# A change to a kernel

A Trainium2 kernel in Tile. Each change is traced through the code before it is run; then its result is given, and at the end why.

## The inputs

From the reference program:

~~~python
D_MODEL = 2048
BATCH = 1
SEQ = 256
DEPTH = 1
DEC_BATCH = 1
DEC_SEQ = 32
PAST_LEN = 128
CHUNK = 64
CONV_WIDTH = 3
D_CONV = D_MODEL
N_CONV_GROUPS = 32
N_RET_HEADS = 8
RET_DK = D_MODEL // 16
RET_DV = D_MODEL // 8
D_RET_QK = N_RET_HEADS * RET_DK
D_RET_V = N_RET_HEADS * RET_DV
D_BRANCH = D_MODEL
ROPE_BASE = 10000.0
EPS = 1e-6
IN_SIZES = (D_CONV, D_CONV, D_CONV, D_CONV, D_RET_QK, D_RET_QK, D_RET_V, D_RET_V, D_MODEL, D_MODEL)
D_IN_TOTAL = sum(IN_SIZES)
SPLIT_POINTS = tuple(int(s) for s in np.cumsum(IN_SIZES)[:-1])
kernel_name = "hybrid_stream_conv_retention_step"
_drawn_inputs = setup_inputs
def setup_inputs(seed: int = 0) -> dict:
    key = jax.random.key(seed)
    ks = jax.random.split(key, 16)
    f32 = jnp.float32
    nrm = lambda k, shape, s: jax.random.normal(k, shape, f32) * s
    return {
        "x_prompt": nrm(ks[0], (BATCH, SEQ, D_MODEL), 1.0),
        "x_sample": nrm(ks[1], (DEC_BATCH, DEC_SEQ, D_MODEL), 1.0),
        "c_prompt": nrm(ks[2], (BATCH, D_MODEL), 1.0),
        "c_sample": nrm(ks[3], (DEC_BATCH, D_MODEL), 1.0),
        "state_conv": nrm(ks[4], (DEPTH, DEC_BATCH, CONV_WIDTH - 1, D_CONV), 1.0),
        "state_ret": nrm(ks[5], (DEPTH, DEC_BATCH, N_RET_HEADS, RET_DK, RET_DV), 1.0),
        "ada_w": nrm(ks[6], (DEPTH, D_MODEL, 3 * D_MODEL), 0.5 * D_MODEL ** -0.5),
        "ada_b": nrm(ks[7], (DEPTH, 3 * D_MODEL), 0.01),
        "norm_pre": 1.0 + nrm(ks[8], (DEPTH, D_MODEL), 0.02),
        "norm_post": 1.0 + nrm(ks[9], (DEPTH, D_MODEL), 0.02),
        "w_in": nrm(ks[10], (DEPTH, D_MODEL, D_IN_TOTAL), D_MODEL ** -0.5),
        "conv_w": nrm(ks[11], (DEPTH, CONV_WIDTH, D_CONV), CONV_WIDTH ** -0.5),
        "conv_b": nrm(ks[12], (DEPTH, D_CONV), 0.01),
        "w_branch": nrm(ks[13], (DEPTH, 2, D_BRANCH, D_MODEL), D_BRANCH ** -0.5),
        "w_out": nrm(ks[14], (DEPTH, D_MODEL, D_MODEL), D_MODEL ** -0.5),
    }
def setup_inputs(seed=0):
    import zlib
    import numpy as np
    out = dict(_drawn_inputs(seed))
    spreads = {}
    factors = {'norm_post': 8.0, 'conv_b': 8.0}
    for name, (base, spread) in spreads.items():
        noise = np.random.default_rng([zlib.crc32(name.encode()), seed]).standard_normal(out[name].shape)
        drawn = base * np.exp(spread * noise) if base else spread * noise
        out[name] = __import__('jax').numpy.asarray(drawn.astype(out[name].dtype))
    for name, factor in factors.items():
        out[name] = (out[name] * factor).astype(out[name].dtype)
    return out
~~~

## The kernel

This version passes the check below.

~~~python
from contextlib import ExitStack
import numpy as np
import concourse.bass as bass
import concourse.tile as tile
from concourse import mybir
from concourse.masks import make_identity
from concourse._compat import with_exitstack
F32 = mybir.dt.float32
F32R = mybir.dt.float32r
AF = mybir.ActivationFunctionType
ALU = mybir.AluOpType
PSUM = bass.MemoryType.PSUM
P = 128
D = 2048
NK = D // P
TP = 256
TS = 32
T = TP + TS
PAST = 128
CHUNK = 64
NH = 8
DK = 128
DV = 256
EPS = 1e-6
WC = 256
KH = 8
NQ = D // WC
RAW = 4
PARTS = 4
MORE_RAW, MORE_PARTS = 1, 2
PIECE = 1024
GROUPS = ((0, 4), (4, 8), (8, 12), (12, 16))
STEPS = [sum(2 * min(4, b - k) + 1 for k in range(a, b, 4)) for a, b in GROUPS]
R_SC, R_CW, R_CB, R_GP, R_AB = 0, 2, 5, 6, 7
NR = 8
O_B, O_CG, O_U, O_ZC = 0, D, 2 * D, 3 * D
O_Q = 4 * D
O_K = O_Q + NH * DK
O_V = O_K + NH * DK
O_ZR = O_V + NH * DV
O_MA = O_ZR + NH * DV
O_MB = O_MA + D
FIRST = (O_Q, O_K, O_V, O_V + 2 * WC)
PB = dict(v=2, kd=1, pr=1, state=1, qs=1)
FV = 2 * (len(FIRST) - 2)
DC = TP + P + TS
def tables():
    f = np.float32
    pos = np.concatenate([np.arange(TP), PAST + np.arange(TS)]).astype(f)
    inv = (10000.0 ** (-np.arange(0, DK, 2, dtype=f).astype(np.float64) / DK)).astype(f)
    ang = (pos[None, :] * inv[:, None]).astype(f).astype(np.float64)
    cos = np.concatenate([np.cos(ang), np.cos(ang)], 0)
    sin = np.concatenate([-np.sin(ang), np.sin(ang)], 0)
    rope = np.stack([cos, sin], 1).astype(f)
    lg = np.log(1.0 - 2.0 ** (-5.0 - np.arange(NH))).astype(f)
    def dec(n):
        return np.exp((lg.reshape((NH,) + (1,) * np.ndim(n)) * np.asarray(n, f)[None]).astype(np.float64))
    j = np.arange(TP)[:, None]
    i = np.arange(TP)[None, :]
    full = dec(np.abs(j - i)) * (j // CHUNK <= i // CHUNK)
    d = np.zeros((P, NH, DC), f)
    d[:, :, :TP] = full[:, :P, :].transpose(1, 0, 2)
    d[:, :, TP:TP + P] = full[:, P:, P:].transpose(1, 0, 2)
    k = np.arange(TS)
    d[:TS, :, TP + P:] = dec(np.abs(k[:, None] - k[None, :])).transpose(1, 0, 2)
    kd = np.ones((P, NH, 3), f)
    kd[:, :, 0] = dec(TP - 1.0 - np.arange(P)).T
    kd[:, :, 1] = dec(TP - 1.0 - P - np.arange(P)).T
    kd[:TS, :, 2] = dec(TS - 1.0 - k).T
    qd = np.broadcast_to(dec(k + 1.0)[None], (P, NH, TS)).astype(f)
    d, kd = (np.float32(DK ** -0.5) * a for a in (d, kd))
    blk = [float(x) for x in dec(np.float32(TS))]
    return np.ascontiguousarray(rope), d, kd, np.ascontiguousarray(qd), blk
@with_exitstack
def hybrid_step(ctx: ExitStack, tc, x_prompt, x_sample, c_prompt, c_sample, state_conv, state_ret,
                ada_w, ada_b, norm_pre, norm_post, w_in, conv_w, conv_b, w_branch, w_out,
                rope_t, dec_t, kdec_t, qdec_t, blk,
                y_prompt, y_sample, nc_prompt, nr_prompt, nc_sample, nr_sample):
    nc = tc.nc
    V, A, G = nc.vector, nc.scalar, nc.gpsimd
    const = ctx.enter_context(tc.tile_pool(name="const", bufs=1))
    wp = ctx.enter_context(tc.tile_pool(name="wp", bufs=2))
    big = ctx.enter_context(tc.tile_pool(name="big", bufs=1))
    tmp = ctx.enter_context(tc.tile_pool(name="tmp", bufs=2))
    acc = ctx.enter_context(tc.tile_pool(name="acc", bufs=4, space=PSUM))
    aux = ctx.enter_context(tc.tile_pool(name="aux", bufs=4, space=PSUM))
    def aux_tile():
        return aux.tile([P, 512], F32, name="aux", tag="aux")
    def acc_tile():
        return acc.tile([P, 512], F32, name="acc", tag="acc")
    def split(src, hi, lo):
        A.copy(out=hi, in_=src)
        V.tensor_tensor(out=lo, in0=src, in1=hi.bitcast(F32), op=ALU.subtract)
    turn, tails, more, count = [0], [], [], {}
    def buffer(tag, size, dtype, bufs, extra):
        n = count[tag] = count.get(tag, -1) + 1
        pool = more[0] if more and n % (bufs + extra) >= bufs else wp
        return pool.tile([P, size], dtype, name=tag, tag=tag, bufs=bufs if pool is wp else extra)
    def weights(w, k0, n, col, width):
        raw = buffer("raw", KH * WC, F32, RAW, MORE_RAW)
        v = raw[:, :n * width].rearrange("p (k c) -> p k c", k=n)
        nc.sync.dma_start(out=v, in_=w[k0 * P:(k0 + n) * P, col:col + width].rearrange("(k p) c -> p k c", p=P))
        return v
    def split_weights(raw):
        n, width = raw.shape[1:]
        m = min(n, PIECE // width)
        for k in range(0, n, m):
            m = min(m, n - k)
            hi = buffer("whi", PIECE, F32R, PARTS, MORE_PARTS)
            lo = buffer("wlo", PIECE, F32R, PARTS, MORE_PARTS)
            hi, lo = (t[:, :m * width].rearrange("p (k c) -> p k c", k=m) for t in (hi, lo))
            split(raw[:, k:k + m], hi, lo)
            yield k, hi, lo
    def accumulate(ps, hi, lo, f, k0, xh, xl, first, last):
        n = hi.shape[1]
        fs = slice(f * P, (f + 1) * P)
        for k in range(n):
            nc.tensor.matmul(ps, hi[:, k, fs], xh[:, k0 + k, :], start=first and k == 0, stop=False)
            nc.tensor.matmul(ps, hi[:, k, fs], xl[:, k0 + k, :], start=False, stop=False)
        for k in range(n):
            nc.tensor.matmul(ps, lo[:, k, fs], xh[:, k0 + k, :], start=False, stop=last and k == n - 1)
    later = iter(())
    def product(w, col, xh, xl):
        out = [acc_tile(), acc_tile()]
        for half in range(2):
            for k, hi, lo in split_weights(weights(w, half * KH, KH, col, WC)):
                kt = half * KH + k
                for f in range(2):
                    accumulate(out[f][:, :T], hi, lo, f, kt, xh, xl, kt == 0, kt + hi.shape[1] == NK)
            if half == 0 and tails:
                tails.pop(0)()
            turn[0] += 1
            if turn[0] % 2 == 0:
                next(later, None)
        return [o[:, :T] for o in out]
    ident = const.tile([P, P], F32, name="ident")
    make_identity(nc, ident)
    neghalf = const.tile([P, 3], F32, name="neghalf")
    V.memset(neghalf, -0.5)
    ones32 = const.tile([P, P], F32, name="ones32")
    V.memset(ones32, 1.0)
    ones = const.tile([P, P], F32R, name="ones")
    V.tensor_copy(ones, ones32)
    def rstd_of(ss, n, width):
        m = tmp.tile([P, 3], F32, name="ms", tag="ms")
        V.tensor_scalar(out=m[:, :width], in0=ss, scalar1=1.0 / n, scalar2=EPS, op0=ALU.mult, op1=ALU.add)
        r = tmp.tile([P, 3], F32, name="rstd", tag="rstd")
        G.tensor_tensor(out=r[:, :width], in0=m[:, :width], in1=neghalf[:, :width], op=ALU.pow)
        return r
    vecs = const.tile([P, NR, NK], F32, name="vecs")
    hh = big.tile([P, NK, T], F32R, name="hh", tag="hh")
    hl = big.tile([P, NK, T], F32R, name="hl", tag="hl")
    cs = const.tile([P, NK, 12], F32R, name="cs")
    sc = const.tile([P, NK, 2], F32, name="sc")
    early = ExitStack()
    fpool = early.enter_context(tc.tile_pool(name="firsts", bufs=1, side="right", reuse_waits="tile"))
    firsts = fpool.tile([P, 4 * len(FIRST), T], F32, name="firsts")
    rows_of = (P, P, TS)
    with tc.tile_pool(name="start", bufs=1, reuse_waits="tile") as st:
        more.append(st)
        A.preload_act_table(AF.Sigmoid)
        def rows(t, r, v, n):
            nc.sync.dma_start(out=t[r * NK:(r + n) * NK], in_=v.rearrange("(k p) -> k p", p=P))
        crows = st.tile([3 * NK, P], F32, name="crows")
        rows(crows, 0, c_prompt[0], 1)
        rows(crows, 1, c_sample[0], 1)
        rows(crows, 2, ada_b[0, D:2 * D], 1)
        x = st.tile([P, 3, D], F32, name="x")
        nc.sync.dma_start(out=x[:, 0, :], in_=x_prompt[0, 0:P])
        vrows = st.tile([NR * NK, P], F32, name="vrows")
        rows(vrows, R_SC, state_conv[0, 0].rearrange("r d -> (r d)"), 2)
        rows(vrows, R_CW, conv_w[0].rearrange("r d -> (r d)"), 3)
        rows(vrows, R_CB, conv_b[0], 1)
        rows(vrows, R_GP, norm_pre[0], 1)
        rows(vrows, R_AB, ada_b[0, 0:D], 1)
        nc.sync.dma_start(out=x[:, 1, :], in_=x_prompt[0, P:TP])
        nc.sync.dma_start(out=x[:TS, 2, :], in_=x_sample[0])
        vp = aux_tile()
        nc.tensor.transpose(out=vp[:, :3 * NK], in_=crows, identity=ident[:3 * NK, :3 * NK])
        cv = vp[:, :2 * NK].rearrange("p (b k) -> p k b", b=2)
        sg = st.tile([P, NK, 2], F32, name="sg")
        A.activation(sg, cv, AF.Sigmoid)
        V.tensor_tensor(out=sc, in0=cv, in1=sg, op=ALU.mult)
        V.memset(cs.bitcast(F32), 0.0)
        split(sc, cs[:, :, 4:6], cs[:, :, 6:8])
        ab1 = st.tile([P, NK], F32, name="ab1")
        V.tensor_scalar(out=ab1, in0=vp[:, 2 * NK:3 * NK], scalar1=1.0, scalar2=None, op0=ALU.add)
        xT = st.tile([P, NK, T], F32, name="xT")
        def load_x():
            vp = aux_tile()
            nc.tensor.transpose(out=vp[:, :NR * NK], in_=vrows, identity=ident)
            V.tensor_copy(vecs, vp[:, :NR * NK].rearrange("p (r k) -> p r k", r=NR))
        def norm_x():
            ss = st.tile([P, 3], F32, name="ss")
            V.memset(ss, 1.0)
            for g in range(3):
                n = rows_of[g]
                junk = xT.rearrange("p k t -> p (k t)")[:, g * T:g * T + D]
                A.activation(junk[:n], x[:n, g, :], AF.Square, accum_out=ss[:n, g:g + 1])
            rx = rstd_of(ss, D, 3)
            for g in range(3):
                n = rows_of[g]
                V.tensor_scalar(out=x[:n, g, :], in0=x[:n, g, :], scalar1=rx[:n, g:g + 1], scalar2=None, op0=ALU.mult)
        def turn_x(k):
            px = aux_tile()
            for g in range(3):
                n = rows_of[g]
                nc.tensor.transpose(out=px[:, g * P:g * P + n], in_=x[:n, g, k * P:(k + 1) * P], identity=ident[:n, :n])
            (A.copy if k % 2 else V.tensor_copy)(out=xT[:, k, :], in_=px[:, :T])
        def modulation(ka, n):
            pm = aux_tile()
            width = n * P
            step = KH * WC // width
            for part in range(2):
                rows_at = slice(4 - 4 * part, 12 - 4 * part)
                for k0 in range(0, NK, step):
                    for kb, hi, lo in split_weights(weights(ada_w[0], k0, step, (1 - part) * D + ka * P, width)):
                        for k in range(hi.shape[1]):
                            kt = k0 + kb + k
                            for w in (hi, lo):
                                nc.tensor.matmul(pm[:8, :width], cs[:, kt, rows_at], w[:, k, :],
                                                 start=(part == 0 and kt == 0 and w is hi),
                                                 stop=(part == 1 and kt == NK - 1 and w is lo))
                    yield
            ms = st.tile([8, 2 * WC], F32, name="modrow", tag="modrow", bufs=2)
            A.copy(out=ms[:, :width], in_=pm[:8, :width])
            yield
            po = aux_tile()
            for f in range(n):
                nc.tensor.transpose(out=po[:, 8 * f:8 * f + 8], in_=ms[:, f * P:(f + 1) * P], identity=ident[:8, :8])
            mod = st.tile([P, 4, 2, 2], F32, name="mod", tag="mod", bufs=2)
            V.tensor_reduce(out=mod[:, :n], in_=po[:, :8 * n].rearrange("p (f s r b) -> p f s b r", s=2, r=2, b=2),
                            axis=mybir.AxisListType.X, op=ALU.add)
            return mod[:, :n, 0, :], mod[:, :n, 1, :]
        def make_h(k0, k1):
            for ka in range(k0, k1, 4):
                n = min(4, k1 - ka)
                ks = slice(ka, ka + n)
                mul = st.tile([P, 4, 2], F32, name="mul", tag="mul", bufs=2)
                add = st.tile([P, 4, 2], F32, name="add", tag="add", bufs=2)
                scale, shift = yield from modulation(ka, n)
                def each(v):
                    return v.unsqueeze(2).broadcast_to([P, n, 2])
                V.tensor_tensor(out=mul[:, :n], in0=scale, in1=each(ab1[:, ks]), op=ALU.add)
                V.tensor_tensor(out=mul[:, :n], in0=mul[:, :n], in1=each(vecs[:, R_GP, ks]), op=ALU.mult)
                V.tensor_tensor(out=add[:, :n], in0=shift, in1=each(vecs[:, R_AB, ks]), op=ALU.add)
                for f in range(n):
                    kt = ka + f
                    h = st.tile([P, T], F32, name="h", tag="h", bufs=2)
                    for b, cols in ((0, slice(0, TP)), (1, slice(TP, T))):
                        if b:
                            V.tensor_scalar(out=h[:, cols], in0=xT[:, kt, cols], scalar1=mul[:, f, b:b + 1],
                                            scalar2=add[:, f, b:b + 1], op0=ALU.mult, op1=ALU.add)
                        else:
                            A.activation(h[:, cols], xT[:, kt, cols], AF.Identity, scale=mul[:, f, b:b + 1],
                                         bias=add[:, f, b:b + 1])
                    split(h, hh[:, kt, :], hl[:, kt, :])
        def first_products(g):
            k0, k1 = GROUPS[g]
            for c, col in enumerate(FIRST):
                ps = [acc_tile()[:, :T] for f in range(4)]
                for ka in range(k0, k1, 4):
                    n = min(4, k1 - ka)
                    for k, hi, lo in split_weights(weights(w_in[0], ka, n, col, 2 * WC)):
                        for f in range(4):
                            accumulate(ps[f], hi, lo, f, ka + k, hh, hl, ka + k == k0, ka + k + hi.shape[1] == k1)
                    yield
                for f in range(4):
                    sums = firsts[:, 4 * c + f, :]
                    if g == 0:
                        A.copy(out=sums, in_=ps[f])
                    else:
                        V.tensor_tensor(out=sums, in0=ps[f], in1=sums, op=ALU.add)
        h0 = make_h(*GROUPS[0])
        load_x()
        norm_x()
        for k in range(2):
            turn_x(k)
        for _ in range(STEPS[0] - 1):
            next(h0)
        for k in range(2, 6):
            turn_x(k)
        for _ in h0:
            pass
        for k in range(6, NK):
            turn_x(k)
        for g in range(len(GROUPS)):
            nxt = make_h(*GROUPS[g + 1]) if g + 1 < len(GROUPS) else iter(())
            total = 0 if g + 1 == len(GROUPS) else STEPS[g + 1]
            own = len(FIRST) * -(-(GROUPS[g][1] - GROUPS[g][0]) // 4)
            done = 0
            for i, _ in enumerate(first_products(g)):
                while done * (own - 1.5) < (i + 1) * total and next(nxt, 0) is None:
                    done += 1
            for _ in nxt:
                pass
        more.clear()
    ybig = ctx.enter_context(tc.tile_pool(name="ybig", bufs=1, reuse_waits="tile"))
    yh = ybig.tile([P, NK, T], F32R, name="yh", tag="yh")
    yl = ybig.tile([P, NK, T], F32R, name="yl", tag="yl")
    with tc.tile_pool(name="ret", bufs=2, reuse_waits="tile") as rp:
        rope = rp.tile([P, 2, T], F32, name="rope", bufs=1)
        A.dma_start(out=rope, in_=rope_t)
        kdec = rp.tile([P, NH, 3], F32, name="kdec", bufs=1)
        A.dma_start(out=kdec, in_=kdec_t)
        qdec = rp.tile([P, NH, TS], F32, name="qdec", bufs=1)
        A.dma_start(out=qdec, in_=qdec_t)
        def rotate(ps, out):
            sw = rp.tile([P, T], F32, name="sw")
            A.copy(out=sw[0:64], in_=ps[64:128])
            A.copy(out=sw[64:128], in_=ps[0:64])
            V.tensor_tensor(out=out, in0=ps, in1=rope[:, 0, :], op=ALU.mult)
            V.tensor_tensor(out=sw, in0=sw, in1=rope[:, 1, :], op=ALU.mult)
            V.tensor_tensor(out=out, in0=out, in1=sw, op=ALU.add)
            return out
        def turned(col, c, name, hp):
            if hp < 2:
                return [rotate(s, s) for s in (firsts[:, 4 * c + 2 * hp + f, :] for f in range(2))]
            return [rotate(ps, rp.tile([P, T], F32, name=name)) for ps in product(w_in[0], col + hp * WC, hh, hl)]
        def parts(shape, name):
            return [rp.tile(shape, F32R, name=name + p, bufs=PB[name]) for p in ("h", "l")]
        def add_product(ps, a, b, ai, bi, first, last):
            nc.tensor.matmul(ps, a[0][ai], b[0][bi], start=first, stop=False)
            nc.tensor.matmul(ps, a[0][ai], b[1][bi], start=False, stop=False)
            nc.tensor.matmul(ps, a[1][ai], b[0][bi], start=False, stop=last)
        def values(h):
            pv = [firsts[:, 8 + 2 * h + f] for f in range(2)] if h < FV else product(w_in[0], O_V + h * DV, hh, hl)
            va, vb = aux_tile(), aux_tile()
            for f in range(2):
                vt = pv[f]
                if h >= FV:
                    vt = rp.tile([P, T], F32, name="vt")
                    A.copy(out=vt, in_=pv[f])
                for g in range(2):
                    nc.tensor.transpose(out=va[:, g * DV + f * P:g * DV + (f + 1) * P], in_=vt[:, g * P:(g + 1) * P], identity=ident)
                nc.tensor.transpose(out=vb[:TS, f * P:(f + 1) * P], in_=vt[:, TP:T], identity=ident)
            v = parts([P, 3, DV], "v")
            split(va.rearrange("p (g e) -> p g e", g=2), v[0][:, 0:2, :], v[1][:, 0:2, :])
            split(vb[:TS, :DV], v[0][:TS, 2, :], v[1][:TS, 2, :])
            return v
        def gates(h):
            pz = product(w_in[0], O_ZR + h * DV, hh, hl)
            zs = rp.tile([P, 2, T], F32, name="zs", bufs=2)
            for f in range(2):
                A.activation(zs[:, f, :], pz[f][:, :T], AF.Sigmoid)
                V.tensor_tensor(out=zs[:, f, :], in0=pz[f][:, :T], in1=zs[:, f, :], op=ALU.mult)
            return zs
        def attend(h, q, k, v, zs):
            state = rp.tile([P, DV], F32, name="state", bufs=1)
            A.dma_start(out=state, in_=state_ret[0, 0, h])
            state2 = parts([P, DV], "state")
            split(state, *state2)
            dec = rp.tile([P, DC], F32, name="dec", bufs=1)
            A.dma_start(out=dec, in_=dec_t[:, h, :])
            pk = aux_tile()
            for g in range(3):
                n = rows_of[g]
                nc.tensor.transpose(out=pk[:n, g * P:(g + 1) * P], in_=k[:, g * P:g * P + n], identity=ident)
            kd = parts([P, 3, DK], "kd")
            for g in range(3):
                n = rows_of[g]
                src, by = pk[:n, g * P:(g + 1) * P], kdec[:n, h, g:g + 1]
                A.activation(kd[0][:n, g, :], src, AF.Identity, scale=by)
                V.scalar_tensor_tensor(out=kd[1][:n, g, :], in0=src, scalar=by, in1=kd[0][:n, g, :].bitcast(F32),
                                       op0=ALU.mult, op1=ALU.subtract)
            psc = aux_tile()
            nc.tensor.matmul(psc[:, 0:TP], k[:, 0:P], q[:, 0:TP], start=True, stop=True)
            nc.tensor.matmul(psc[:, TP:TP + P], k[:, P:TP], q[:, P:TP], start=True, stop=True)
            nc.tensor.matmul(psc[:TS, TP + P:DC], k[:, TP:T], q[:, TP:T], start=True, stop=True)
            pr = rp.tile([P, DC], F32, name="pr", bufs=1)
            V.tensor_tensor(out=pr[:, :TP + P], in0=psc[:, :TP + P], in1=dec[:, :TP + P], op=ALU.mult)
            V.tensor_tensor(out=pr[:TS, TP + P:], in0=psc[:TS, TP + P:DC], in1=dec[:TS, TP + P:], op=ALU.mult)
            pr2 = parts([P, DC], "pr")
            split(pr[:, :TP + P], pr2[0][:, :TP + P], pr2[1][:, :TP + P])
            split(pr[:TS, TP + P:], pr2[0][:TS, TP + P:], pr2[1][:TS, TP + P:])
            qs = rp.tile([P, TS], F32, name="qs")
            V.tensor_tensor(out=qs, in0=q[:, TP:T], in1=qdec[:, h, :], op=ALU.mult)
            qs2 = parts([P, TS], "qs")
            split(qs, *qs2)
            every, few = slice(None), slice(0, TS)
            pst = aux_tile()
            for g in range(2):
                add_product(pst[:, 0:DV], kd, v, (every, g), (every, g), g == 0, g == 1)
            add_product(pst[:, DV:2 * DV], kd, v, (few, 2), (few, 2), True, True)
            ns = rp.tile([P, 2, DV], F32, name="ns", bufs=1)
            A.copy(out=ns[:, 0, :], in_=pst[:, 0:DV])
            V.scalar_tensor_tensor(out=ns[:, 1, :], in0=state, scalar=blk[h], in1=pst[:, DV:2 * DV],
                                   op0=ALU.mult, op1=ALU.add)
            nc.sync.dma_start(out=nr_prompt[0, 0, h], in_=ns[:, 0, :])
            nc.sync.dma_start(out=nr_sample[0, 0, h], in_=ns[:, 1, :])
            po, ps = aux_tile(), aux_tile()
            add_product(po[:, 0:DV], pr2, v, (every, slice(0, P)), (every, 0), True, True)
            add_product(po[:, DV:2 * DV], pr2, v, (every, slice(P, TP)), (every, 0), True, False)
            add_product(po[:, DV:2 * DV], pr2, v, (every, slice(TP, TP + P)), (every, 1), False, True)
            add_product(ps[:TS, 0:DV], qs2, state2, (every,), (every,), True, False)
            add_product(ps[:TS, 0:DV], pr2, v, (few, slice(TP + P, DC)), (few, 2), False, True)
            so = rp.tile([P, 3], F32, name="so")
            V.memset(so, 1.0)
            on = rp.tile([P, 3, DV], F32, name="on", bufs=1)
            src = (po[:, 0:DV], po[:, DV:2 * DV], ps[:TS, 0:DV])
            for g in range(3):
                n = rows_of[g]
                A.activation(on[:n, g, :], src[g], AF.Square, accum_out=so[:n, g:g + 1])
            ro = rstd_of(so, DV, 3)
            for g in range(3):
                n = rows_of[g]
                V.tensor_scalar(out=on[:n, g, :], in0=src[g], scalar1=ro[:n, g:g + 1], scalar2=None, op0=ALU.mult)
            tails.append(lambda: finish(h, on, zs))
        def finish(h, on, zs):
            for f in range(2):
                py = aux_tile()
                for g in range(3):
                    n = rows_of[g]
                    nc.tensor.transpose(out=py[:, g * P:g * P + n], in_=on[:n, g, f * P:(f + 1) * P], identity=ident[:n, :n])
                y = rp.tile([P, T], F32, name="y")
                V.tensor_tensor(out=y, in0=py[:, :T], in1=zs[:, f, :], op=ALU.mult)
                split(y, yh[:, 2 * h + f, :], yl[:, 2 * h + f, :])
        for hp in range(NH // 2):
            qr = turned(O_Q, 0, "q", hp)
            kr = turned(O_K, 1, "k", hp)
            for f in range(2):
                h = 2 * hp + f
                v = values(h)
                zs = gates(h)
                attend(h, qr[f], kr[f], v, zs)
        tails.pop(0)()
    early.close()
    pbig = ctx.enter_context(tc.tile_pool(name="pbig", bufs=1, reuse_waits="tile"))
    part = pbig.tile([P, NK, T], F32, name="part", tag="part")
    gbc = pbig.tile([P, 2, D], F32, name="gbc", tag="gbc")
    def gate(q):
        cols = slice(q * WC, (q + 1) * WC)
        ga = gbc[:, :, cols]
        for half in range(2):
            for k in range(KH):
                kt = half * KH + k
                if k == 0:
                    raw = weights(ada_w[0], half * KH, KH, 2 * D + q * WC, WC)
                for b in range(2):
                    if kt == 0:
                        V.tensor_scalar(out=ga[:, b], in0=raw[:, k], scalar1=sc[:, kt, b:b + 1], scalar2=None, op0=ALU.mult)
                    else:
                        V.scalar_tensor_tensor(out=ga[:, b], in0=raw[:, k], scalar=sc[:, kt, b:b + 1],
                                               in1=ga[:, b], op0=ALU.mult, op1=ALU.add)
                if k % 4 == 3:
                    yield
        gh = gp.tile([P, 2, WC], F32R, name="gh", tag="gh")
        gl = gp.tile([P, 2, WC], F32R, name="gl", tag="gl")
        split(ga, gh, gl)
        pg = aux_tile()
        nc.tensor.matmul(pg, ones, gh.rearrange("p b c -> p (b c)"), start=True, stop=False)
        nc.tensor.matmul(pg, ones, gl.rearrange("p b c -> p (b c)"), start=False, stop=True)
        br = gp.tile([P, 2, WC], F32, name="br", tag="br")
        A.dma_start(out=br[:, 0, :], in_=ada_b[0:1, 2 * D + q * WC:2 * D + (q + 1) * WC].broadcast_to([P, WC]))
        A.dma_start(out=br[:, 1, :], in_=norm_post[0:1, cols].broadcast_to([P, WC]))
        for b in range(2):
            V.tensor_tensor(out=ga[:, b], in0=pg[:, b * WC:(b + 1) * WC], in1=br[:, 0, :], op=ALU.add)
            V.tensor_tensor(out=ga[:, b], in0=ga[:, b], in1=br[:, 1, :], op=ALU.mult)
        yield
    def gates_all():
        for q in range(NQ):
            yield from gate(q)
    later = gates_all()
    gp = pbig
    with tc.tile_pool(name="mrg", bufs=2, reuse_waits="tile") as mp:
        for q in range(NQ):
            pm = product(w_in[0], O_MB + q * WC, hh, hl)
            sg = []
            for f in range(2):
                s = mp.tile([P, T], F32, name="sgm", bufs=4)
                A.activation(s, pm[f][:, :T], AF.Sigmoid)
                sg.append(s)
            pb = product(w_branch[0, 1], q * WC, yh, yl)
            for f in range(2):
                V.tensor_tensor(out=part[:, 2 * q + f, :], in0=pb[f][:, :T], in1=sg[f], op=ALU.mult)
    ch = ybig.tile([P, NK, T], F32R, name="ch", tag="yh")
    cl = ybig.tile([P, NK, T], F32R, name="cl", tag="yl")
    HG = 2
    S0 = HG + TP
    GW = S0 + HG + TS
    with tc.tile_pool(name="cnv", bufs=2, reuse_waits="tile") as cp:
        last = cp.tile([P, NK, 4], F32, name="last", bufs=1)
        for q in range(NQ):
            pc = product(w_in[0], O_CG + q * WC, hh, hl)
            cg = []
            for f in range(2):
                c = cp.tile([P, T], F32, name="cg")
                A.copy(out=c, in_=pc[f][:, :T])
                cg.append(c)
            pu = product(w_in[0], O_U + q * WC, hh, hl)
            cv = []
            for f in range(2):
                kt = 2 * q + f
                g = cp.tile([P, GW], F32, name="g")
                V.memset(g[:, 0:HG], 0.0)
                V.tensor_copy(g[:, S0:S0 + HG], vecs[:, R_SC:R_SC + 2, kt])
                V.tensor_tensor(out=g[:, HG:S0], in0=pu[f][:, :TP], in1=cg[f][:, :TP], op=ALU.mult)
                V.tensor_tensor(out=g[:, S0 + HG:], in0=pu[f][:, TP:T], in1=cg[f][:, TP:], op=ALU.mult)
                V.tensor_copy(last[:, kt, 0:2], g[:, S0 - 2:S0])
                V.tensor_copy(last[:, kt, 2:4], g[:, GW - 2:GW])
                o = cp.tile([P, GW], F32, name="o")
                n = GW - 2
                V.tensor_scalar(out=o[:, :n], in0=g[:, 0:n], scalar1=vecs[:, R_CW, kt:kt + 1],
                                scalar2=vecs[:, R_CB, kt:kt + 1], op0=ALU.mult, op1=ALU.add)
                for j in (1, 2):
                    V.scalar_tensor_tensor(out=o[:, :n], in0=g[:, j:j + n], scalar=vecs[:, R_CW + j, kt:kt + 1],
                                           in1=o[:, :n], op0=ALU.mult, op1=ALU.add)
                cv.append(o)
            pz = product(w_in[0], O_ZC + q * WC, hh, hl)
            zz = []
            for f in range(2):
                z = cp.tile([P, T], F32, name="z")
                A.activation(z, pz[f][:, :T], AF.Sigmoid)
                V.tensor_tensor(out=z, in0=pz[f][:, :T], in1=z, op=ALU.mult)
                V.tensor_tensor(out=z[:, :TP], in0=z[:, :TP], in1=cv[f][:, :TP], op=ALU.mult)
                V.tensor_tensor(out=z[:, TP:], in0=z[:, TP:], in1=cv[f][:, S0:S0 + TS], op=ALU.mult)
                zz.append(z)
            pb = product(w_in[0], O_B + q * WC, hh, hl)
            for f in range(2):
                V.tensor_tensor(out=zz[f], in0=pb[f][:, :T], in1=zz[f], op=ALU.mult)
                split(zz[f], ch[:, 2 * q + f, :], cl[:, 2 * q + f, :])
        lr = cp.tile([4, D], F32, name="lr", bufs=1)
        for b in range(4):
            pl = aux_tile()
            for k in range(4):
                nc.tensor.transpose(out=pl[:4, k * P:(k + 1) * P], in_=last[:, 4 * b + k, :], identity=ident)
            V.tensor_copy(lr[:, b * 512:(b + 1) * 512], pl[:4, :])
        A.dma_start(out=nc_prompt[0, 0], in_=lr[0:2])
        A.dma_start(out=nc_sample[0, 0], in_=lr[2:4])
    for _ in later:
        pass
    with tc.tile_pool(name="sgp", bufs=1, reuse_waits="tile") as sp:
        sig = sp.tile([P, NK, T], F32, name="sig")
        for q in range(NQ):
            pm = product(w_in[0], O_MA + q * WC, hh, hl)
            for f in range(2):
                A.activation(sig[:, 2 * q + f, :], pm[f][:, :T], AF.Sigmoid)
        mh = big.tile([P, NK, T], F32R, name="mh", tag="hh")
        ml = big.tile([P, NK, T], F32R, name="ml", tag="hl")
        for q in range(NQ):
            pb = product(w_branch[0, 0], q * WC, ch, cl)
            for f in range(2):
                kt = 2 * q + f
                V.tensor_tensor(out=sig[:, kt, :], in0=pb[f][:, :T], in1=sig[:, kt, :], op=ALU.mult)
                V.tensor_tensor(out=sig[:, kt, :], in0=part[:, kt, :], in1=sig[:, kt, :], op=ALU.add)
                split(sig[:, kt, :], mh[:, kt, :], ml[:, kt, :])
    with tc.tile_pool(name="fin", bufs=2, reuse_waits="tile") as fp:
        so = fp.tile([P, 3, NQ], F32, name="so", bufs=1)
        V.memset(so, 1.0)
        x01 = ybig.tile([P, 2, D], F32, name="x01", tag="yh")
        t01 = pbig.tile([P, 2, D], F32, name="t01", tag="part")
        xt2 = ybig.tile([P, 2, D], F32, name="xt2", tag="yl")
        xs = (x01[:, 0, :], x01[:, 1, :], xt2[:, 0, :])
        ts = (t01[:, 0, :], t01[:, 1, :], xt2[:, 1, :])
        A.dma_start(out=x01, in_=x_prompt[0].rearrange("(g p) d -> p g d", p=P))
        A.dma_start(out=xs[2][:TS], in_=x_sample[0])
        for q in range(NQ):
            cols = slice(q * WC, (q + 1) * WC)
            pm = product(w_out[0], q * WC, mh, ml)
            pa, pb = aux_tile(), aux_tile()
            for f in range(2):
                o = fp.tile([P, T], F32, name="of")
                A.copy(out=o, in_=pm[f][:, :T])
                for g in range(2):
                    nc.tensor.transpose(out=pa[:, g * WC + f * P:g * WC + (f + 1) * P], in_=o[:, g * P:(g + 1) * P], identity=ident)
                nc.tensor.transpose(out=pb[:TS, f * P:(f + 1) * P], in_=o[:, TP:T], identity=ident)
            src = (pa[:, 0:WC], pa[:, WC:2 * WC], pb[:TS, 0:WC])
            for g in range(3):
                n = rows_of[g]
                A.activation(ts[g][:n, cols], src[g], AF.Square, accum_out=so[:n, g, q:q + 1])
            if q == NQ - 2:
                sm = fp.tile([P, 3], F32, name="sm", bufs=1)
                V.tensor_reduce(out=sm, in_=so[:, :, :NQ - 1], axis=mybir.AxisListType.X, op=ALU.add)
                V.tensor_scalar(out=sm, in0=sm, scalar1=1.0 / D, scalar2=EPS, op0=ALU.mult, op1=ALU.add)
            if q == NQ - 1:
                V.scalar_tensor_tensor(out=sm, in0=so[:, :, q], scalar=1.0 / D, in1=sm, op0=ALU.mult, op1=ALU.add)
                rr = fp.tile([P, 3], F32, name="rr", bufs=1)
                G.tensor_tensor(out=rr, in0=sm, in1=neghalf, op=ALU.pow)
            for g in range(3):
                n = rows_of[g]
                V.tensor_tensor(out=ts[g][:n, cols], in0=src[g], in1=gbc[:n, 0 if g < 2 else 1, cols], op=ALU.mult)
        outs = (y_prompt[0, 0:P], y_prompt[0, P:TP], y_sample[0])
        W = D // 4
        for g, p, w in ((0, 0, 2), (0, 2, 2), (1, 0, 2), (1, 2, 2), (2, 0, 4)):
            n = rows_of[g]
            c = slice(p * W, (p + w) * W)
            V.scalar_tensor_tensor(out=xs[g][:n, c], in0=ts[g][:n, c], scalar=rr[:n, g:g + 1], in1=xs[g][:n, c],
                                   op0=ALU.mult, op1=ALU.add)
            (nc.sync if p % 2 else A).dma_start(out=outs[g][:, c], in_=xs[g][:n, c])
_INS = ["x_prompt", "x_sample", "c_prompt", "c_sample", "state_conv", "state_ret", "ada_w", "ada_b", "norm_pre",
        "norm_post", "w_in", "conv_w", "conv_b", "w_branch", "w_out"]
_OUTS = [((1, TP, D), "float32"), ((1, TS, D), "float32"), ((1, 1, 2, D), "float32"),
         ((1, 1, NH, DK, DV), "float32"), ((1, 1, 2, D), "float32"), ((1, 1, NH, DK, DV), "float32")]
def kernel(**inputs):
    import concourse.bacc as _bacc
    from concourse.bass_utils import run_bass_kernel_spmd as _run
    nc = _bacc.Bacc("TRN2", target_bir_lowering=False, num_devices=1)
    arrays, args = {}, []
    *consts, blk = tables()
    named = [(n, np.ascontiguousarray(inputs[n])) for n in _INS]
    named += list(zip(["rope_t", "dec_t", "kdec_t", "qdec_t"], consts))
    for name, a in named:
        arrays[f"in_{name}_dram"] = a
        args.append(nc.dram_tensor(f"in_{name}_dram", a.shape, mybir.dt.from_np(a.dtype), kind="ExternalInput").ap())
    args.append(blk)
    for i, (shape, dtype) in enumerate(_OUTS):
        dt = mybir.dt.from_np(np.dtype(dtype))
        args.append(nc.dram_tensor(f"out_{i}_dram", shape, dt, kind="ExternalOutput").ap())
    with tile.TileContext(nc) as tc:
        hybrid_step(tc, *args)
    r = _run(nc, [arrays], core_ids=[0])
    return tuple(r.results[0][f"out_{i}_dram"] for i in range(len(_OUTS)))
~~~

## The check

Each version is built for the chip and then run in the instruction-level simulator with its race detector on. The run must end, and the outputs must be finite and agree with the reference within bounds. A version can fail by a data race, a semaphore race, a deadlock, NaN or inf, wrong values, a read of memory that it has not written, or a refusal by the build. The simulator fills memory that was never written with NaN and refuses most reads of bytes that still belong to an earlier tile. Tile gives a tile its slot at its first write; tiles of one tag take their slots in the order in which the code first writes them, while other ready work may be reordered; a deadlock over slots is found when the kernel is built.

## Change 1, to the kernel above

~~~diff
--- before.py
+++ after.py
@@ -91,7 +91,7 @@
     def split(src, hi, lo):
         A.copy(out=hi, in_=src)
         V.tensor_tensor(out=lo, in0=src, in1=hi.bitcast(F32), op=ALU.subtract)
-    turn, tails, more, count = [0], [], [], {}
+    turn, more, count = [0], [], {}
     def buffer(tag, size, dtype, bufs, extra):
         n = count[tag] = count.get(tag, -1) + 1
         pool = more[0] if more and n % (bufs + extra) >= bufs else wp
@@ -120,6 +120,12 @@
         for k in range(n):
             nc.tensor.matmul(ps, lo[:, k, fs], xh[:, k0 + k, :], start=False, stop=last and k == n - 1)
     later = iter(())
+    side = []
+    def step():
+        while side:
+            if next(side[0], 0) is None:
+                return
+            side.pop(0)
     def product(w, col, xh, xl):
         out = [acc_tile(), acc_tile()]
         for half in range(2):
@@ -127,8 +133,7 @@
                 kt = half * KH + k
                 for f in range(2):
                     accumulate(out[f][:, :T], hi, lo, f, kt, xh, xl, kt == 0, kt + hi.shape[1] == NK)
-            if half == 0 and tails:
-                tails.pop(0)()
+                    step()
             turn[0] += 1
             if turn[0] % 2 == 0:
                 next(later, None)
@@ -324,20 +329,12 @@
             nc.tensor.matmul(ps, a[0][ai], b[1][bi], start=False, stop=False)
             nc.tensor.matmul(ps, a[1][ai], b[0][bi], start=False, stop=last)
         def values(h):
-            pv = [firsts[:, 8 + 2 * h + f] for f in range(2)] if h < FV else product(w_in[0], O_V + h * DV, hh, hl)
-            va, vb = aux_tile(), aux_tile()
-            for f in range(2):
-                vt = pv[f]
-                if h >= FV:
-                    vt = rp.tile([P, T], F32, name="vt")
-                    A.copy(out=vt, in_=pv[f])
-                for g in range(2):
-                    nc.tensor.transpose(out=va[:, g * DV + f * P:g * DV + (f + 1) * P], in_=vt[:, g * P:(g + 1) * P], identity=ident)
-                nc.tensor.transpose(out=vb[:TS, f * P:(f + 1) * P], in_=vt[:, TP:T], identity=ident)
-            v = parts([P, 3, DV], "v")
-            split(va.rearrange("p (g e) -> p g e", g=2), v[0][:, 0:2, :], v[1][:, 0:2, :])
-            split(vb[:TS, :DV], v[0][:TS, 2, :], v[1][:TS, 2, :])
-            return v
+            if h < FV:
+                return [firsts[:, 8 + 2 * h + f] for f in range(2)]
+            vt = rp.tile([P, 2, T], F32, name="vt")
+            for f, pv in enumerate(product(w_in[0], O_V + h * DV, hh, hl)):
+                A.copy(out=vt[:, f, :], in_=pv)
+            return [vt[:, f, :] for f in range(2)]
         def gates(h):
             pz = product(w_in[0], O_ZR + h * DV, hh, hl)
             zs = rp.tile([P, 2, T], F32, name="zs", bufs=2)
@@ -345,7 +342,7 @@
                 A.activation(zs[:, f, :], pz[f][:, :T], AF.Sigmoid)
                 V.tensor_tensor(out=zs[:, f, :], in0=pz[f][:, :T], in1=zs[:, f, :], op=ALU.mult)
             return zs
-        def attend(h, q, k, v, zs):
+        def attend(h, q, k, vt, zs):
             state = rp.tile([P, DV], F32, name="state", bufs=1)
             A.dma_start(out=state, in_=state_ret[0, 0, h])
             state2 = parts([P, DV], "state")
@@ -363,6 +360,16 @@
                 A.activation(kd[0][:n, g, :], src, AF.Identity, scale=by)
                 V.scalar_tensor_tensor(out=kd[1][:n, g, :], in0=src, scalar=by, in1=kd[0][:n, g, :].bitcast(F32),
                                        op0=ALU.mult, op1=ALU.subtract)
+            yield
+            va, vb = aux_tile(), aux_tile()
+            for f in range(2):
+                for g in range(2):
+                    nc.tensor.transpose(out=va[:, g * DV + f * P:g * DV + (f + 1) * P], in_=vt[f][:, g * P:(g + 1) * P], identity=ident)
+                nc.tensor.transpose(out=vb[:TS, f * P:(f + 1) * P], in_=vt[f][:, TP:T], identity=ident)
+            v = parts([P, 3, DV], "v")
+            split(va.rearrange("p (g e) -> p g e", g=2), v[0][:, 0:2, :], v[1][:, 0:2, :])
+            split(vb[:TS, :DV], v[0][:TS, 2, :], v[1][:TS, 2, :])
+            yield
             psc = aux_tile()
             nc.tensor.matmul(psc[:, 0:TP], k[:, 0:P], q[:, 0:TP], start=True, stop=True)
             nc.tensor.matmul(psc[:, TP:TP + P], k[:, P:TP], q[:, P:TP], start=True, stop=True)
@@ -377,6 +384,7 @@
             V.tensor_tensor(out=qs, in0=q[:, TP:T], in1=qdec[:, h, :], op=ALU.mult)
             qs2 = parts([P, TS], "qs")
             split(qs, *qs2)
+            yield
             every, few = slice(None), slice(0, TS)
             pst = aux_tile()
             for g in range(2):
@@ -388,6 +396,7 @@
                                    op0=ALU.mult, op1=ALU.add)
             nc.sync.dma_start(out=nr_prompt[0, 0, h], in_=ns[:, 0, :])
             nc.sync.dma_start(out=nr_sample[0, 0, h], in_=ns[:, 1, :])
+            yield
             po, ps = aux_tile(), aux_tile()
             add_product(po[:, 0:DV], pr2, v, (every, slice(0, P)), (every, 0), True, True)
             add_product(po[:, DV:2 * DV], pr2, v, (every, slice(P, TP)), (every, 0), True, False)
@@ -405,8 +414,8 @@
             for g in range(3):
                 n = rows_of[g]
                 V.tensor_scalar(out=on[:n, g, :], in0=src[g], scalar1=ro[:n, g:g + 1], scalar2=None, op0=ALU.mult)
-            tails.append(lambda: finish(h, on, zs))
-        def finish(h, on, zs):
+            for _ in range(3):
+                yield
             for f in range(2):
                 py = aux_tile()
                 for g in range(3):
@@ -422,8 +431,12 @@
                 h = 2 * hp + f
                 v = values(h)
                 zs = gates(h)
-                attend(h, qr[f], kr[f], v, zs)
-        tails.pop(0)()
+                while len(side) > 1:
+                    step()
+                side.append(attend(h, qr[f], kr[f], v, zs))
+        beside = product(w_in[0], O_MB, hh, hl)
+        while side:
+            step()
     early.close()
     pbig = ctx.enter_context(tc.tile_pool(name="pbig", bufs=1, reuse_waits="tile"))
     part = pbig.tile([P, NK, T], F32, name="part", tag="part")
@@ -464,7 +477,7 @@
     gp = pbig
     with tc.tile_pool(name="mrg", bufs=2, reuse_waits="tile") as mp:
         for q in range(NQ):
-            pm = product(w_in[0], O_MB + q * WC, hh, hl)
+            pm = beside if q == 0 else product(w_in[0], O_MB + q * WC, hh, hl)
             sg = []
             for f in range(2):
                 s = mp.tile([P, T], F32, name="sgm", bufs=4)
~~~

### Trace

1. The diff in order.
 - Hunk 1 drops `tails`. Hunk 2 adds the list `side` and `step()`. Hunk 3 removes the `tails` call and calls `step()` after each `accumulate` in `product`.
 - Hunk 4: `values` returns slices of `firsts` for `h < FV`, else slices of a `vt` of shape `[P, 2, T]` (was `[P, T]`), with the pool's default `bufs=2`.
 - Hunks 5 to 9: `attend` becomes a generator. The value transposes (`va`, `vb`, tags `vh`/`vl`) move in after `kd`, yields are added, and the body of `finish` is appended.
 - Hunk 10: the head loop drains, then appends a generator. `beside = product(w_in[0], O_MB, hh, hl)` is built inside pool `ret`.
 - Hunk 11: the `mrg` loop takes `beside` at `q == 0`.

2. Does `step()` behave? `next(side[0], 0) is None` holds at a bare yield and returns. At exhaustion the result is 0, so the entry is popped and the next one, if any, starts. `product` cuts each half into pieces of `1024 // 256 = 4` k-tiles, so 2 pieces times 2 values of f give 4 steps per half and 8 per product. `attend` has yields after kd, v, psc/qs and pst, then three more: 7 yields, 8 segments. One product finishes exactly one head. `step` inside `modulation` is a local name and shadows nothing needed.

3. First trips. Head 0: no generator is waiting. Head 1: `values(1)` has no product; `gates(1)` runs 8 steps, so attend(0) ends before the new `zs` is written. Head 2: `turned` with hp=1 rotates `firsts` indices 2, 3, 6 and 7; attend(1) is still unstarted and reads indices 1 and 5. They are disjoint, and `gates(2)` finishes it.

4. Middle trips. attend(3) runs inside `product` for q at hp=2. attend(4) runs inside the product of `values(5)`, before `vt` of head 5 is written. attend(5) reads `qr[1]` and `kr[1]` of hp=2; the q product of hp=3 supplies its 8 steps before either `rotate` writes a "q" or "k" slot. No reader is emitted behind a new writer of its slot. Last trip: attend(7) runs inside `beside`, and `while side` finds nothing left.

5. Could the late `finish` part read a replaced `on` (bufs=1) or `zs` (bufs=2)? `on` of head h is written in segment 5 and read in segment 8; the next head's `on` is written a product later. `zs` of h+1 is first written after the product in `gates(h+1)`, and by then segment 8 of h is emitted. Closed by the emission order.

6. PSUM. acc has 4 banks and aux 4: all 8. The interleaved `attend` matmuls with `start=True` fall in aux banks. The Trainium skill's PSUM page says the written-bits are cleared over the output's own 2 KiB bank, so the open groups in `out[0]` and `out[1]` keep their bits. Within aux, `pst` and `po` run their two column groups one after another, as before. `beside` holds two acc banks; the next product, `w_branch`, takes the other two, and the sigmoids that free the first pair are emitted ahead of it. No slot cycle appears.

7. Operands. `vt[:, f, :]` is a [128, 288] F32 SBUF slice. Its transposes take `[:, g*128:(g+1)*128]` and `[:, 256:288]`, as before, written by `A.copy` from PSUM or by `first_products` into `firsts`. `va` (512 columns) is fully written before its split; `vb[:TS, :DV]` likewise. All bytes read have writers.

8. Space. `vt` grows from 2×1152 to 2×2304 bytes while pool `ret` is open beside `firsts` (closed only at `early.close()`) and `ybig`. Does it still fit? Outside `ret`, per partition:
 - const: 512 + 32 + 512 + 512 + 512 + 768 + 128 = 2976
 - wp: raw 4×8192, whi 4×4096, wlo 4×4096 = 65536
 - big: 2×18432 = 36864
 - tmp: two tags of two 32-byte slots = 128
 - firsts: 16×1152 = 18432
 - ybig: 36864
 - subtotal 160800

9. Pool `ret`, per partition:
 - rope 2304, kdec 96, qdec 1024: 3424
 - sw, q, k at 2304 each: 10336
 - vh and vl, 2×3072 each: 22624
 - kdh, kdl at 1536: 25696
 - prh, prl at 416×4 = 1664: 29024
 - stateh, statel at 1024: 31072
 - qsh, qsl at 128: 31328
 - vt 2×2304: 35936
 - zs 2×2304: 40544
 - state 1024, dec 1664, pr 1664: 44896
 - qs 256, ns 2048, so 64: 47264
 - on 3072, y 2304: 52640

10. The total is 160800 + 52640 = 213440 bytes. The Trainium skill's SBUF page gives 224 KiB active less 16 KiB of descriptor scratch: 229376 − 16384 = 212992. The sum is 448 bytes over. Before the change it was 213440 − 2304 = 211136, under by 1856, which agrees with the passing version. Padding accounts for only tens of bytes (neghalf, ms, rstd, so): even with their raw sizes the sum stays above 212992.

11. Does anything else in the change shrink the pool to compensate? `tails` held no memory; `on`, `zs`, `y` and every `PB` count are unchanged; `beside` uses PSUM and the existing weight tags. Could `firsts` be gone by then? No: it is read by `values` and `turned`, and `early.close()` stands after the `ret` block. Nothing offsets the 2304 bytes.

12. Other phases: start 123936 + 75488 = 199424; `cnv` and `sgp` near 201000. Only `ret` exceeds the limit.

13. Weighing: the interleaving, slot order, PSUM groups and late reads all close. The space excess is met while the kernel is built, on every schedule, before any instruction runs. The forecast is a refusal for lack of SBUF in pool `ret`; the residual doubt is the 448-byte margin against the exact usable limit.

Verdict before the run: the build refuses it (chance of passing: 10 in 100).

### Result

The version was refused by the build.

~~~text
ValueError: Not enough space for pool "ret" with 51.40625 kb per partition, max_allocated=0 in MemoryType.SB. There was 50.8125 kb per partition left
  Pool allocated at kernel.py:306
  line 623, in kernel: hybrid_step(tc, *args)
~~~

## Trying a fix

Steps 8 to 10 found this fault. Pool "ret" asks 51.40625 kb, the 52640 bytes of step 9, against 50.8125 kb (52032) left: 608 bytes over. The wider `vt` added 2304; one buffer takes exactly that back and keeps both halves for the generator.

~~~diff
--- before.py
+++ after.py
@@ -332,5 +332,5 @@
             if h < FV:
                 return [firsts[:, 8 + 2 * h + f] for f in range(2)]
-            vt = rp.tile([P, 2, T], F32, name="vt")
+            vt = rp.tile([P, 2, T], F32, name="vt", bufs=1)
             for f, pv in enumerate(product(w_in[0], O_V + h * DV, hh, hl)):
                 A.copy(out=vt[:, f, :], in_=pv)
~~~

Pool `ret` falls to 50336 bytes against 52032, leaving 1696. The new risk is the single slot. `vt` is first written after the product in `values`; attend(4) ends in that product of head 5, attend(5) in the q product of `hp` 3, and attend(6) in that of `values(7)`. Every old read is therefore emitted before the next write, with no slot cycle. The doubt left is a fault that the refusal hid. Chance of passing: 93 in 100.

The patched version passed the check.

The run confirms that the pool now fits and that the check finds no second fault behind the refusal; the patched version was not run on a chip. The patch cures the fault for the check and keeps the whole change. It gives up the second `vt` slot, so a new copy waits for the old transposes. `bufs=1` on `y` would free 1152 bytes, also enough by count, but no run tested it.

## Why change 1 failed

A pool must fit in the bytes left per partition beside every pool still open, and each tag without `offset=` costs the padded size of its largest tile times its buffer count. The rule comes from the build's own allocator. Before the change the `[P, T]` tile took 1152 bytes in each of two slots, which kept `ret` at 50336 bytes and within the space left.

On a chip. The build refuses this version, so no program exists and nothing reaches a chip.

The trace in hindsight. The forecast was right, and steps 8 to 11 decided it.

Step 10 is false in two numbers and in what it says of padding. "448 bytes over" should be 608, because the message leaves 52032 bytes and not 212992 − 160800 = 52192. "under by 1856" should be 1696. No printed line accounts for the 160 bytes between the two. "Padding accounts for only tens of bytes" is also false: `neghalf` 20, `ms` and `rstd` 80, `so` 40 make 140; the sum still stays above the limit.

Step 13 repeats the 448, which should be 608 there too; the result settles its doubt over the margin. The patched version keeps the interleaving of steps 2 to 6, and the check finds no fault there.

To carry over. When a change widens the largest tile of a tag, multiply the growth by the tag's buffer count and add up every pool open at that point in bytes. Where the margin is a few hundred bytes, allow for bytes that the printed code does not account for.
